# A change to a kernel

A Trainium2 kernel in Tile. Each change is traced through the code before it is run; then its result is given, and at the end why.

## The inputs

From the reference program:

~~~python
D_MODEL = 1024
BATCH = 1
SEQ = 512
DEPTH = 2
HEAD_DIM = 64
ATTN_HEADS = 8
ATTN_KV_HEADS = 2
ATTN_GROUP = ATTN_HEADS // ATTN_KV_HEADS
WINDOW = 128
ATTN_BLOCK = 128
ROPE_THETA = 10000.0
RET_HEADS = 4
RET_DK = 64
RET_DV = 64
RET_CHUNK = 128
GLA_HEADS = 4
GLA_DK = 32
GLA_DV = 64
GLA_CHUNK = 64
GLA_GATE_RANK = 16
GLA_GATE_NORMALIZER = 16.0
EPS = 1e-6
ATTN_W = ATTN_HEADS * HEAD_DIM
RET_W = RET_HEADS * RET_DV
GLA_W = GLA_HEADS * GLA_DV
D_MIX = ATTN_W + RET_W + GLA_W
IN_SIZES = (
    ATTN_HEADS * HEAD_DIM, ATTN_KV_HEADS * HEAD_DIM, ATTN_KV_HEADS * HEAD_DIM, ATTN_W,
    RET_HEADS * RET_DK, RET_HEADS * RET_DK, RET_HEADS * RET_DV, RET_W,
    GLA_HEADS * GLA_DK, GLA_HEADS * GLA_DK, GLA_HEADS * GLA_DV, GLA_W,
    GLA_GATE_RANK,
)
D_IN = sum(IN_SIZES)
IN_SPLITS = [int(s) for s in np.cumsum(IN_SIZES)[:-1]]
GRID_W = 64
CTX_LEN = 256
Q_BLOCK = 128
NEG_INF = -1e30
A_Q_HEADS = 8
A_KV_HEADS = 2
A_GROUP = A_Q_HEADS // A_KV_HEADS
B_HEADS = 8
def setup_inputs(seed=0):
    out = dict(first_inputs(seed))
    for name, value in second_inputs(seed + 1).items():
        if name != "x":
            out[name + "_2"] = value
    return out
def setup_inputs(seed=0):
    import zlib
    import numpy as np
    out = dict(_drawn_inputs(seed))
    spreads = {}
    factors = {'b_mod': 2.86,
     'pre_norm_gain': 3.553,
     'post_norm_gain': 6.371,
     'attn_sinks': 8.0,
     'gla_gate_b': 8.0,
     'gla_norm_gain': 8.0,
     'ev_sink_2': 8.0,
     'ev_q_norm_2': 6.237,
     'od_qk_norm_2': 8.0,
     'od_lambda_2': 8.0,
     'od_subln_2': 2.746}
    for name, (base, spread) in spreads.items():
        noise = np.random.default_rng([zlib.crc32(name.encode()), seed]).standard_normal(out[name].shape)
        drawn = base * np.exp(spread * noise) if base else spread * noise
        out[name] = __import__('jax').numpy.asarray(drawn.astype(out[name].dtype))
    for name, factor in factors.items():
        out[name] = (out[name] * factor).astype(out[name].dtype)
    return out
~~~

## The kernel

This version passes the check below. Parts that the changes do not touch are left out, as marked.

~~~python
import math
from contextlib import ExitStack
from functools import partial
import numpy as np
import concourse.bass as bass
import concourse.tile as tile
from concourse import mybir
from concourse._compat import with_exitstack
F32 = mybir.dt.float32
F32R = mybir.dt.float32r
I32 = mybir.dt.int32
U8 = mybir.dt.uint8
# ... lines 13 to 17 left out
D = 1024
KD = D // 128
S = 512
NT = S // 128
CL = 256
NCT = CL // 128
TK = S + CL
# ... lines 25 to 27 left out
HGROUPS = [(0, 8), (8, 8), (16, 6)]
# ... lines 29 to 88 left out
def _consts():
# ... lines 90 to 121 left out
    dec = np.zeros((128, 4, S))
# ... lines 123 to 129 left out
    ph = np.repeat([math.pi / 2, 0.0], 64).astype(np.float32)
# ... lines 131 to 147 left out
class Net:
    def __init__(self, ctx, tc, I, out):
        self.tc, self.nc, self.I, self.out = tc, tc.nc, I, out
        p = lambda name, **kw: ctx.enter_context(tc.tile_pool(name=name, bufs=1, **kw))
        self.common = self.cp = p("const")
        self.sb = p("work")
        self.ps = p("psum", space=PSUM)
# ... lines 155 to 161 left out
    def phase(self, name):
        return self.tc.tile_pool(name=self.name(name), bufs=1, side="right", reuse_waits="tile")
    def tl(self, pool, shape, dt, tag, bufs):
        return pool.tile(shape, dt, tag=tag, bufs=bufs, name=self.name(tag))
    def pg(self, shape, dt=F32):
        return self.tl(self.sb, shape, dt, "pg", 10)
    def rp(self, shape, dt=F32):
        return self.tl(self.sb, shape, dt, "rp", 9)
    def sm(self, shape, dt=F32):
        return self.tl(self.sb, shape, dt, "sm", 24)
    def area(self, pool, name, **bufs):
        return lambda kind, shape, dt=F32: self.tl(pool, shape, dt, name + kind, bufs[kind])
    def bank(self, shape, tag="b"):
        return self.tl(self.ps, shape, F32, tag, 2)
    def wide(self):
        return self.tl(self.ps, [128, 2, 512], F32, "s", 2)
    def oy1(self, T):
        if T == S:
            return self.tl(self.sb, [128, 4, T], F32, "oy", 2)
        return self.tl(self.c2, [128, 4, T], F32, "oc", 2)
    def oy(self, T):
        return [self.oy1(T) for _ in range(2)]
    def new_h(self, T, pool=None):
        if T == S:
            return tuple(self.tl(self.sb, [128, KD, T], F32R, t, 1) for t in ("hh", "hl"))
        t = self.tl(self.sb if pool is None else pool, [128, 2, KD, T], F32R, "hh" if pool is None else "hc", 1)
        return t[:, 0], t[:, 1]
    def const(self, name, shape, dt=F32, src=None):
        t = self.cp.tile(shape, dt, tag=name, name=name)
        self.nc.sync.dma_start(t, self.I[name] if src is None else src)
        return t
    def const_r(self, t, shape, name):
        r = self.cp.tile(shape, F32R, tag=name, name=name)
        self.nc.vector.tensor_copy(r, t)
# ... lines 196 to 202 stand in the diff
            s = min(live, key=lambda s: s[2] / s[1])
            try:
                next(s[0])
                s[2] += 1
            except StopIteration as e:
                live.remove(s)
                if s is first:
# ... lines 210 to 217 stand in the diff
            next(b)
            if last is not None:
                self.steps(last)
                yield
            last = b
        self.steps(last)
        yield
    def chain(self, *gens):
        for g in gens:
            yield from g
# ... lines 228 to 230 left out
    def tick(self):
        if self.bg is None:
            return
        self.due += self.rate
        while self.due >= 1 and self.bg is not None:
            self.due -= 1
            if next(self.bg, self) is self:
                self.bg = None
    def drain(self):
        if self.bg is not None:
# ... lines 241 to 245 left out
    def mm(self, out, lhsT, rhs, start, stop):
        self.nc.tensor.matmul(out, lhsT, rhs, start=start, stop=stop)
    def mms(self, out, pairs):
        for i, (a, b) in enumerate(pairs):
            self.mm(out, a, b, i == 0, i == len(pairs) - 1)
    def lo(self, out, src, hi, scale=1.0, eng="pool"):
# ... lines 252 to 255 left out
    def split(self, src, hi, lo, scale=1.0, eng="pool"):
# ... lines 257 to 261 left out
    def split_ps(self, src, hi, lo, scale=1.0):
        self.split(src, hi, lo, scale, "dve")
    def weights(self, src, n):
# ... lines 265 to 267 left out
        hi = self.tl(self.sb, [128, 1024], F32R, "wh", 2)
        lo = self.tl(self.sb, [128, 1024], F32R, "wl", 2)
# ... lines 270 to 272 left out
        return hi, lo
    lo_cycle = 3
    def dense(self, src, h, T, ks=range(KD), tag="d"):
        hi, lo = self.weights(src, len(ks) * 128)
        ps = self.bank([128, T], tag)
        pairs = []
        for i, k in enumerate(ks):
            w = slice(i * 128, i * 128 + 128)
            pairs += [(hi[:, w], h[0][:, k, :]), (hi[:, w], h[1][:, k, :])]
        for i, k in enumerate(ks):
            pairs += [(lo[:, i * 128:i * 128 + 128], h[0][:, k, :])]
        self.mms(ps, pairs)
        return ps
    def dense_tok(self, src, h, T, n, per):
        nt = T // 128
        acc = [self.wide() for _ in range(-(-nt // 2))]
        views = [acc[t // 2][:, t % 2, :n] for t in range(nt)]
        for k0 in range(0, KD, per):
            m = min(per, KD - k0)
            hi, lo = self.weights(src[:, k0:k0 + m, :].rearrange("p k c -> p (k c)"), m * n)
            for t in range(nt):
                tok = slice(t * 128, t * 128 + 128)
                for i in range(m):
                    w = slice(i * n, i * n + n)
                    k = k0 + i
                    self.mm(views[t], h[0][:, k, tok], hi[:, w], k == 0, False)
                    self.mm(views[t], h[1][:, k, tok], hi[:, w], False, False)
                    self.mm(views[t], h[0][:, k, tok], lo[:, w], False, k == KD - 1)
        return views
    def three(self, ps, w, hs):
        pairs = []
        for (wh, wl), (hh, hl) in zip(w, hs):
            pairs += [(wh, hh), (wh, hl), (wl, hh)]
        self.mms(ps, pairs)
        return ps
    def rstd_cols(self, sq_tiles, T, groups, width, add=False):
        nc = self.nc
        nt = T // 128
        groups, add = (self.ones_col, True) if groups is None else (groups, add)
        per = groups.shape[-1]
        n = per if add else per * len(sq_tiles)
# ... lines 314 to 320 stand in the diff
        ms = self.sm([128, nt, n])
        nc.vector.tensor_scalar(ms, ps, 1.0 / width, EPS, op0=ALU.mult, op1=ALU.add)
        r = self.sm([128, nt, n])
        nc.gpsimd.tensor_tensor(r, ms, self.mhalf[:, None, :].to_broadcast([128, nt, n]), op=ALU.pow)
        return r
    def spread(self, cols, T, reps=None):
        nt = T // 128
        ps = self.bank([128, T])
        if reps is None:
            src = lambda t: cols[:, t, :].to_broadcast([128, 128])
        else:
            n = 128 // reps
            rep = self.rp([128, nt, n, reps])
            self.nc.vector.tensor_copy(rep, cols[:, :, :, None].to_broadcast([128, nt, n, reps]))
            src = lambda t: rep[:, t].rearrange("p a b -> p (a b)")
        for t in range(nt):
            self.nc.tensor.transpose(ps[:, t * 128:t * 128 + 128], src(t), self.ident)
        return ps
    def square(self, x, T):
# ... lines 340 to 345 stand in the diff
        self.nc.scalar.copy(o, r)
        return o
    def prenorm(self, *a, **kw):
        return self.run_through(self.prenorm_steps(*a, **kw))
    def run_through(self, g):
        while True:
            try:
                next(g)
            except StopIteration as e:
                return e.value
# ... lines 356 to 362 stand in the diff
            nc.vector.scalar_tensor_tensor(t, x[:, k, :], gain[:, k:k + 1], r, op0=ALU.mult, op1=ALU.mult)
            if k % 2:
                nc.scalar.activation(h[0][:, k, :], t, AF.Identity, bias=shift[:, k:k + 1])
# ... lines 366 to 374 left out
    def postnorm_steps(self, x, y, ysq, T, gain):
        nc = self.nc
        r = self.rstd(ysq, T)
        for k in range(KD):
            t = self.rp([128, T])
# ... lines 380 to 382 left out
    def boundary(self, y, ysq, xsrc, gain, nxt, xdst):
        nc = self.nc
        with self.phase("x") as ph:
            x = ph.tile([128, KD, S], F32, name=self.name("x"))
# ... lines 387 to 389 left out
            if y is not None:
                yield from self.postnorm_steps(x, y, ysq, S, gain)
            if xdst is not None:
# ... lines 393 to 395 left out
            if nxt is not None:
                return (yield from self.prenorm_steps(x, S, *nxt))
    def proj(self, f, ps, y, sq, T, first=True, last=True):
        nc = self.nc
        dst = y[f // 4][:, f % 4, :]
        if first:
            nc.scalar.copy(dst, ps)
        else:
            nc.vector.tensor_add(dst, ps, dst)
        if not last:
            return None
        t = self.square(dst, T)
        if sq is None or f == KD - 1:
            return (sq or []) + [t]
        nc.gpsimd.tensor_add(sq[0], sq[0], t)
        return sq
# ... lines 412 to 419 left out
    def mods_new(self, bias, groups, vecs, name):
        cp = self.common
        outs = [cp.tile([128, n * KD], F32, tag=f"{name}{i}", name=f"{name}{i}") for i, (_, n) in enumerate(vecs)]
        b = cp.tile([128, groups * KD], F32, tag=name + "b", name=name + "b")
        self.nc.sync.dma_start(b, bias)
        return outs, b, vecs
# ... lines 426 to 435 stand in the diff
                    nc.sync.dma_start(raw, wsrc[g, k, :, half * 512:half * 512 + 512])
                    for i in use:
                        v = vecs[i][0][:, k:k + 1]
                        if k == 0:
# ... lines 440 to 451 stand in the diff
        return t
    def gain2(self, gain, gate, name):
        t = self.common.tile([128, KD], F32, tag=name, name=name)
        self.nc.vector.tensor_tensor(t, gain, gate, op=ALU.mult)
        return t
    def rope(self, f1, f2, tab, T, scale=1.0):
        nc = self.nc
        out = []
        if tab is None:
            for f in (f1, f2):
                hi, lo = self.rp([128, T], F32R), self.rp([128, T])
                self.split_ps(f(), hi, lo, scale)
                out.append((hi, lo))
# ... lines 465 to 467 left out
        a, b = self.rp([128, T]), self.rp([128, T])
# ... lines 469 to 471 left out
        c, d = self.rp([128, T]), self.rp([128, T])
# ... lines 473 to 476 left out
        for x in (a, c):
            hi = self.rp([128, T], F32R)
            self.split(x, hi, x, scale, "dve")
            out.append((hi, x))
        return out
    def rope_both(self, x, tab, T):
        nc = self.nc
        hi, m = self.rp([128, T], F32R), self.rp([128, T])
        if tab is None:
# ... lines 486 to 488 left out
        w = self.rp([128, T])
# ... lines 490 to 496 left out
    def put(self, dst, src):
        self.nc.sync.dma_start(dst, src if src.dtype == F32 else src.bitcast(F32))
    def get(self, dst, src):
        self.nc.sync.dma_start(dst.bitcast(F32), src)
    def q_put(self, scr, pieces, h0, n=4, r=32):
# ... lines 502 to 505 left out
    def k_put(self, scr, pieces, h0, c0, T, n=4):
        for xi, parts in enumerate(pieces):
            for hl, t in enumerate(parts):
                dst = scr[hl, xi * 32:xi * 32 + 32, h0:h0 + n, c0:c0 + T]
                self.put(dst.rearrange("r h t -> h r t"), t)
    def k_put_both(self, scr, parts, c0, T):
        for hl, t in enumerate(parts):
            for xi in range(2):
                dst = scr[hl, xi * 32:xi * 32 + 32, 0:2, c0:c0 + T]
# ... lines 515 to 517 left out
        for hl in range(2):
# ... lines 519 to 527 left out
    def vsplit(self, ps, heads):
        t = self.tl(self.vp, [128, heads, 2, 64], F32R, f"v{heads}", 4)
        src = ps.rearrange("p (h d) -> p h d", d=64)
        self.split_ps(src, t[:, :, 0, :], t[:, :, 1, :])
        return t
    def softmax(self, at, sp, sink=None, want_sums=False):
# ... lines 534 to 542 left out
        P = []
# ... lines 544 to 562 left out
    def pv(self, P, kts, vpairs):
        nc = self.nc
        n = len(P) * 128
        o = self.bank([128, n], "d")
        for kt, key in kts:
            pt = self.bank([128, n])
            for m in range(len(P)):
                nc.tensor.transpose(pt[:, m * 128:m * 128 + 128], P[m][:, kt * 128:kt * 128 + 128], self.ident)
            hl = self.pg([128, n], F32R), self.pg([128, n], F32R)
            self.split_ps(pt, *hl)
            vs = vpairs(key)
            for i, (v, part) in enumerate(vs):
                self.mm(o, v, hl[part], kt == kts[0][0] and i == 0, kt == kts[-1][0] and i == len(vs) - 1)
        return o
    def halves(self, ps, dst, T, r=None):
        nc = self.nc
        t = self.pg([64, T])
        nc.scalar.copy(t, ps[64:128])
        if r is None:
            for d, sel in dst:
                nc.vector.tensor_add(d, sel(ps[0:64]), sel(t))
            return
        rs = self.pg([64, T])
        nc.scalar.copy(rs, self.spread(r[:, :, None], T)[0:64])
        nc.vector.tensor_add(t, ps[0:64], t)
        for d, sel in dst:
            nc.gpsimd.tensor_tensor(d, sel(t), sel(rs), op=ALU.mult)
    def heads_out(self, ps, o, g, b, r):
        dst = []
# ... lines 592 to 598 left out
        nc.scalar.activation(t, ps, AF.Tanh, scale=0.5)
        nc.vector.scalar_tensor_tensor(t, t, 1.0, ps, op0=ALU.add, op1=ALU.mult)
# ... lines 601 to 610 left out
    def split_o(self, o, T, h, ks=range(KD)):
# ... lines 612 to 614 left out
    def out_proj(self, wsrc, h, T, y0=None, done=()):
        y, sq = [self.oy1(T) if y0 is None else y0, self.oy1(T)], None
        for f in range(KD):
            ks = range(KD) if f >= 4 or not done else [k for k in range(KD) if k not in done]
            ps = self.dense(wsrc[f, :, ks[0]:ks[-1] + 1].rearrange("p k c -> p (k c)"), h, T, ks, "db"[f % 2])
            sq = self.proj(f, ps, y, sq, T, len(ks) == KD)
            yield
        return y, sq
    def out_head(self, wsrc, h, T, y0, ks):
        for f in range(4):
            ps = self.dense(wsrc[f, :, ks[0]:ks[-1] + 1].rearrange("p k c -> p (k c)"), h, T, ks)
            self.proj(f, ps, [y0], None, T, True, False)
            yield
    def result(self, g):
        return self.weave((g, 1))
    def angles(self):
        nc, I = self.nc, self.I
# ... lines 632 to 660 left out
    def load_angles(self, tab):
        out = []
        for i, t in enumerate(tab):
            d = self.tl(self.vp, [128, S], F32, f"tab{i}", 1)
            for h in range(4):
                self.nc.sync.dma_start(d[32 * h:32 * h + 32], t)
            out.append(d)
        return out
    def load_tab(self, src, T):
        out = []
        for i in range(2):
            d = self.tl(self.vp, [128, T], F32, f"tab{i}", 1)
            self.nc.sync.dma_start(d, src[:, i, :T])
            out.append(d)
        return out
    def gla(self, q, k, gv, ga, l, o, ph):
        nc = self.nc
        gw, gb = self.gw[l], self.gb[l]
        lg = self.bank([128, NT, 128])
        for t in range(NT):
            self.mm(lg[:, t, :], ga[:, t * 128:t * 128 + 128], gw, True, False)
            self.mm(lg[:, t, :], self.ones_row, gb, False, True)
        e = self.pg([128, NT, 128])
# ... lines 684 to 687 left out
        la = [self.tl(ph, [128, NT, 128], F32R, f"la{i}", 1) for i in range(2)]
        self.split(e, *la, 1.0 / 16.0)
        acc = self.tl(self.sb, [128, 4, S], F32, "oy", 2)
        A = [acc[:, t, :].rearrange("p (h i) -> p h i", h=4) for t in range(NT)]
        for t in range(NT):
            nc.gpsimd.memset(A[t], 0.0)
        HT = 2
        qblk = [[self.tl(ph, [128, HT, 4, 128], F32R, f"qb{i}{j}", 1) for i in range(2)] for j in range(2)]
        for qb in qblk:
            for q_ in qb:
                for t in range(HT):
                    nc.vector.tensor_copy(q_[:, t], A[0])
# ... lines 700 to 706 stand in the diff
                ps = self.bank([128, 3, 128])
                self.mms(ps.rearrange("p l t -> p (l t)"), [(la[0][:, t, :], w), (la[1][:, t, :], w)])
                if p == 2 and t in (1, 2):
                    nc.vector.tensor_copy(tot[:, t - 1:t], ps[:, 1, 127:128])
                nc.scalar.activation(f[:, t], ps, AF.Exp)
                if p == 2 and t in (0, 3):
                    i = t // 3
                    nc.scalar.activation(fx[:, i, :], ps[:, 2 - i, :], AF.Exp, bias=tot[:, i:i + 1])
            return f
        v4 = lambda a: a.rearrange("p (t i) -> p t i", i=128)
        N2 = HT * 128
        count = [0]
        def level(zk, zq):
            kh, kl = self.pg([128, N2], F32R), self.pg([128, N2], F32R)
            self.split(zk, kh, kl)
            qb = qblk[count[0] % 2]
            count[0] += 1
            for h in range(4):
                r = slice(32 * h, 32 * h + 32)
                if h % 2:
                    nc.vector.tensor_copy(qb[0][r, :, h, :], v4(zq[r]))
                else:
                    nc.scalar.copy(qb[0][r, :, h, :], v4(zq[r]))
                self.lo(qb[1][r, :, h, :], v4(zq[r]), qb[0][r, :, h, :], eng="dve" if h % 2 else "pool")
            return kh, kl, qb
        def pair(lv, jk, jq):
            kh, kl, qb = lv
            ps = self.bank([128, 4, 128])
            c = slice(jk * 128, jk * 128 + 128)
            fl = lambda a: a.rearrange("p h t -> p (h t)")
            self.mms(fl(ps), [(kh[:, c], fl(qb[0][:, jq])), (kh[:, c], fl(qb[1][:, jq])), (kl[:, c], fl(qb[0][:, jq]))])
            return ps
        def prod(parts):
            z = self.pg([128, N2])
            zv = v4(z)
            for i, x, f in parts:
# ... lines 743 to 764 stand in the diff
                    prod([(0, qv[:, 2], pre[:, 2]), (1, qv[:, 3], fx[:, 1])]))]
        where = {(0, 1): (0, 0, 0), (2, 3): (0, 1, 1), (0, 2): (1, 0, 0), (0, 3): (1, 0, 1), (1, 2): (1, 1, 0),
                 (1, 3): (1, 1, 1)}
        acc = [self.wide() for _ in range(2)]
        for jt in range(NT):
            for i0 in range(jt - jt % 2, NT, 2):
                its = range(max(i0, jt), i0 + 2)
                n = len(its) * 128
                hl = [self.tl(ph, [128, 4, n], F32R, "A", 2) for _ in range(2)]
                for x, it in enumerate(its):
                    w = slice(x * 128, x * 128 + 128)
                    if it == jt:
                        self.split(A[jt], hl[0][:, :, w], hl[1][:, :, w])
                    else:
                        i, ck, cq = where[jt, it]
                        self.split_ps(pair(lv[i], ck, cq), hl[0][:, :, w], hl[1][:, :, w])
                q0 = its[0] * 128
                for h in range(4):
                    v = gv[jt][:, h].rearrange("p a d -> p (a d)")
                    for i in range(2):
                        self.mm(acc[h // 2][:, h % 2, q0:q0 + n], v, hl[i][:, h, :],
                                jt == 0 and i0 == 0 and i == 0, jt == NT - 1 and i == 1)
# ... lines 787 to 803 stand in the diff
            self.mms(ps, [(kk[:, c], q[:, jt * 128:]) for kk in k])
            p = self.pg([128, n])
            nc.vector.tensor_tensor(p, ps, dec[:, :n], op=ALU.mult)
# ... lines 807 to 828 stand in the diff
            for m in range(4):
                qq = q[m][:, b * 128:b * 128 + 128]
                self.mms(sp[:, m, :], [(qq, kh[:, kc]), (qq, kl[:, kc]), (self.ident_r, self.amask[:, min(b, 1), :])])
# ... lines 832 to 855 stand in the diff
            for g in range(2):
                self.q_put(aq, self.rope(partial(fm, 7 + 2 * g), partial(fm, 8 + 2 * g), tab, S, 0.125), 4 * g)
                yield
# ... lines 859 to 868 stand in the diff
            nc.scalar.copy(k, fm(1))
            gv, ga = [], []
            for v in self.dense_tok(I["w_tok_a"][l], h, S, 272, 3):
                gv.append(self.vsplit(v[:, 0:256], 4))
                t = self.sm([128, 16])
                nc.scalar.copy(t, v[:, 256:272])
                ga.append(t)
            gt = self.bank([16, S])
            for t in range(NT):
# ... lines 878 to 901 stand in the diff
        self.ident_r = self.const_r(self.ident, [128, 128], "ident_r")
        self.blk = self.const("blk", [128, 7])
        self.ones_col = self.blk[:, 6:7]
# ... lines 905 to 914 left out
    def setup1(self):
        nc, I = self.nc, self.I
# ... lines 917 to 930 left out
        self.sink1 = self.const("sink1", [128, 16], src=I["attn_sinks"].to_broadcast([128, 16]))
        self.gla_gain = self.const("gla_gain", [128, 2])
        self.gw, self.gb = [], []
        for l in range(2):
            self.gw.append(self.const(f"gw{l}", [16, 128], src=I["gla_gate_w"][l]))
            self.gb.append(self.const(f"gb{l}", [1, 128], src=I["gla_gate_b"][l:l + 1]))
# ... lines 937 to 943 left out
        nc, I = self.nc, self.I
# ... lines 945 to 986 left out
    def latent(self, fs, T, gains):
        nc = self.nc
        xs = []
# ... lines 990 to 995 left out
        for i, (x, g) in enumerate(zip(xs, gains)):
            nc.vector.scalar_tensor_tensor(x, x, g, r, op0=ALU.mult, op1=ALU.mult)
            hl = [self.tl(self.vp, [128, T], F32R, f"lat{i}{p}", 1) for p in range(2)]
# ... lines 999 to 1001 left out
    def even_project(self, h, T, c0, rope):
        nc, I = self.nc, self.I
# ... lines 1004 to 1018 left out
        def latent():
            (ck,) = self.latent([partial(fm, 6)], T, [self.mla_gain[:, 2:3]])
            hi, lo = self.weights(I["ev_w_ukv"], 1024)
# ... lines 1022 to 1040 left out
            hi, lo = self.rp([32, T], F32R), self.rp([32, T])
# ... lines 1042 to 1055 left out
            sb = 96 ** -0.5
# ... lines 1057 to 1072 left out
    def even_window(self, at, qs, va, vac, o):
        def blocks():
            for g in range(2):
                kh, kl = self.k_get(at, self.eka, g, 0, TK)
# ... lines 1077 to 1079 left out
        def block(g, b, kh, kl, q):
            t0, t1 = max(b - 1, 0), min(b + 1, NT - 1)
            n = (t1 - t0 + 1) * 128
            loc = slice(CL + t0 * 128, CL + t0 * 128 + n)
            mask = self.bmask[:, 128 if b == 0 else 0:][:, :n]
            def score(m):
                w = self.wide()
                qq = q[m][:, b * 128:b * 128 + 128]
                self.mms(w[:, 0, 512 - n:], [(qq, kh[:, loc]), (qq, kl[:, loc]), (self.ident_r, mask)])
                self.mms(w[:, 1, :CL], [(qq, kh[:, :CL]), (qq, kl[:, :CL])])
                return w.rearrange("p a c -> p (a c)")[:, 512 - n:512 + CL]
            P, r = self.softmax(at, [partial(score, m) for m in range(4)], self.sink2[:, 4 * g:4 * g + 4])
            yield
            kts = [(i, va[t0 + i]) for i in range(n // 128)] + [(n // 128 + i, vac[i]) for i in range(NCT)]
            ps = self.pv(P, kts, lambda v: [(v[:, g].rearrange("p a d -> p (a d)"), i) for i in range(2)])
            self.heads_out(ps, o, g, b, r)
        return self.lagged(blocks())
    def even_ctx_window(self, at, qs, vac, o):
# ... lines 1098 to 1103 left out
        def block(g, b, kh, kl, q):
            sp = self.wide().rearrange("p a (c n) -> p (a c) n", c=2)
            for m in range(4):
                qq = q[m][:, b * 128:b * 128 + 128]
                self.mms(sp[:, m, :], [(qq, kh), (qq, kl)])
            P, r = self.softmax(at, sp, self.sink2[:, 4 * g:4 * g + 4])
            yield
            ps = self.pv(P, [(i, vac[i]) for i in range(NCT)],
                         lambda v: [(v[:, g].rearrange("p a d -> p (a d)"), i) for i in range(2)])
            self.heads_out(ps, o, g, b, r)
# ... lines 1114 to 1120 left out
    def even_latent(self, at, sc, T, K, o):
# ... lines 1122 to 1125 left out
        def block(hd):
            kh, kl = self.k_get(at, self.ekn, hd, 0, K)
            qn = self.q_get(at, sc["qn"], hd, T)
            qp = at("q", [128, T], F32R)
            for d in range(2):
                self.get(qp[d * 64:d * 64 + 64], sc["qp"][:, hd, :])
            v = at("v", [128, K // 128, 128], F32R)
            self.get(v, self.evb[:, :K // 128, hd, :])
            def score(t):
                tok = slice(t * 128, t * 128 + 128)
                return self.scores([(qn[:, tok], kh), (qn[:, tok], kl), (qp[:, tok], kp)], K)
            P, r = self.softmax(at, [partial(score, t) for t in range(nt)])
            yield
            ps = self.pv(P, [(i, i) for i in range(K // 128)], lambda i: [(v[:, i, :], a) for a in range(2)])
            self.halves(ps, [(o[64 * (hd % 2):64 * (hd % 2) + 64, hd // 2, :], lambda a: a)], T, r)
        return self.lagged(block(hd) for hd in range(8))
    def qknorm(self, fs, T, gains):
        nc = self.nc
        xs, sq = [], []
# ... lines 1145 to 1167 left out
    def odd_project(self, h, T, c0, rope):
        nc, I = self.nc, self.I
# ... lines 1170 to 1174 left out
        def values(i):
            for t, v in enumerate(self.dense_tok(I[f"od_w_tok{i}"], h, T, 384 - 128 * i, 2 + 2 * i)):
                hl = self.rp([128, 2, 2, 128], F32R)
                src = v[:, 0:256].rearrange("p (h d) -> p h d", h=2)
                self.split_ps(src, hl[:, 0], hl[:, 1])
                self.put(self.ovd[:, c0 // 128 + t, :, 2 * i:2 * i + 2, :].rearrange("p a h d -> p a (h d)"),
                         hl.rearrange("p a h d -> p a (h d)"))
                if i == 0:
                    vc = self.rp([128, 2, 2, 64], F32R)
                    src = v[:, 256:384].rearrange("p (g d) -> p g d", g=2)
                    self.split_ps(src, vc[:, :, 0], vc[:, :, 1])
                    self.put(self.ovc[:, c0 // 128 + t], vc.rearrange("p g a d -> p g (a d)"))
            yield
# ... lines 1188 to 1201 left out
    def odd_gqa(self, at, qs, o):
        def blocks():
            for g in range(2):
                kh, kl = self.k_get(at, self.okc, g, 0, TK)
# ... lines 1206 to 1210 left out
        def block(g, b, kh, kl, v, q):
            score = lambda m: self.scores([(q[m][:, b * 128:b * 128 + 128], k) for k in (kh, kl)], TK)
            P, r = self.softmax(at, [partial(score, m) for m in range(4)])
            yield
            ps = self.pv(P, [(i, i) for i in range(TK // 128)], lambda i: [(v[:, i, :], a) for a in range(2)])
            self.heads_out(ps, o, g, b, r)
        return self.lagged(blocks())
    def odd_diff(self, at, qs, o):
        nc = self.nc
        def block(h):
# ... lines 1221 to 1225 left out
            A = []
            rn = self.sm([128, NT])
            for t in range(NT):
                tok = slice(t * 128, t * 128 + 128)
                score = lambda j: self.scores([(q[j][:, tok], kk) for kk in k[j]], TK)
                P, r, sums = self.softmax(at, [partial(score, j) for j in range(2)], want_sums=True)
# ... lines 1232 to 1243 left out
            r = self.rstd([self.square(x, S)], S, 128)
            nc.vector.scalar_tensor_tensor(o[:, h, :], x, self.subln, r, op0=ALU.mult, op1=ALU.mult)
        return self.lagged(block(h) for h in range(4))
    def ffn(self, l, h, T, hid_new):
        nc, I = self.nc, self.I
        wi, wo = I["ffn_w_in"], I["ffn_w_out"]
        y, sq = self.oy(T), None
        for gi, (j0, n) in enumerate(HGROUPS):
# ... lines 1252 to 1258 left out
            for f in range(KD):
                ps = self.dense(wo[l, f, :, j0:j0 + n].rearrange("p k c -> p (k c)"), hid, T, range(n), "db"[f % 2])
                sq = self.proj(f, ps, y, sq, T, gi == 0, gi == len(HGROUPS) - 1)
                yield
        return y, sq
# ... lines 1264 to 1274 left out
    def run(self):
        nc, I = self.nc, self.I
        self.setup()
        m1 = self.mod1
        x1, x2, x3, x4 = (self.scr([128, KD, S], f"x{i}") for i in range(4))
        with self.phase("c1") as self.c1:
            self.mp = self.c1
            self.steps(self.mods(m1[0], I["w_mod"][0], (1, 0)))
            self.setup1()
# ... lines 1284 to 1297 stand in the diff
            m, mc = self.mods2(0, *ada[0][0])
            xc = self.c2.tile([128, KD, CL], F32, name="xc")
# ... lines 1300 to 1306 stand in the diff
                                   (self.chain(winc(), latc()), 8))
                oc = self.oy(CL)
                sc, va, win, lat = self.even_project(h, S, CL, True)
                with self.phase("ctxa") as ph:
                    at = self.area(ph, "c", kp=1, k=4, q=8, v=2, p=8)
                    self.weave((self.chain(self.even_ctx_window(at, scc["q"], vac, oc[0]),
                                           self.even_latent(at, scc, CL, CL, oc[1])), 12),
                               (win(), 4))
                o = self.oy(S)
                with self.phase("win") as ph:
                    at = self.area(ph, "e", k=2, q=5, p=9)
                    self.weave((self.even_window(at, sc["q"], va, vac, o[0]), 8), (lat(), 7))
            with self.phase("cf") as cf:
                def context():
                    yc, sqc = yield from self.out_proj(I["ev_w_out"], self.split_o(oc, CL, self.new_h(CL, cf)), CL)
# ... lines 1322 to 1324 left out
                    def hid():
                        t = self.tl(cf, [128, 2, KD, CL], F32R, "hid", 1)
                        return t[:, 0], t[:, 1]
                    yc, sqc = yield from self.ffn(0, hc, CL, hid)
                    self.postnorm(xc, yc, sqc, CL, mc[3])
                rest = context()
                with self.phase("lat") as ph:
                    at = self.area(ph, "e", kp=1, k=2, q=2, v=1, p=4)
                    self.weave((self.even_latent(at, sc, S, TK, o[1]), 8), (rest, 45), until=True)
                y, sq = self.result(self.out_proj(I["ev_w_out"], self.split_o(o, S, self.new_h(S)), S))
                h = self.weave((self.boundary(y, sq, x2, m[1], m[2], x3), 18), (rest, 12))
            with self.phase("ffn") as ph:
                self.mp = ph
                self.background(self.mods(ada[1], I["ada_w"][1], (1, 0, 2, 4, 3, 5)), 2.2)
                hid = lambda: [self.tl(ph, [128, KD, S], F32R, "hid", 2) for _ in range(2)]
                y, sq = self.result(self.ffn(0, h, S, hid))
# ... lines 1341 to 1343 left out
            with self.phase("ctx") as self.vp:
# ... lines 1345 to 1348 left out
        with self.phase("odd") as ph:
# ... lines 1350 to 1359 left out
            y0 = self.oy1(S)
# ... lines 1361 to 1364 left out
        y, sq = self.result(self.out_proj(I["od_w_out"], h, S, y0, range(4)))
        h = self.result(self.boundary(y, sq, x4, m[1], m[2], x1))
        with self.phase("ffn") as ph:
            hid = lambda: [self.tl(ph, [128, KD, S], F32R, "hid", 2) for _ in range(2)]
            y, sq = self.result(self.ffn(1, h, S, hid))
        self.result(self.boundary(y, sq, x1, m[3], None, self.out))
def _layout(a):
    f1, (ta, tb) = _block1_cols()
    sq = np.arange(D).reshape(KD, 128)
# ... lines 1374 to 1416 left out
def kernel(**inputs):
# ... lines 1418 to 1421 left out
    I = {k: nc.dram_tensor(f"in_{k}", v.shape, mybir.dt.from_np(v.dtype), kind="ExternalInput").ap()
# ... lines 1423 to 1429 left out
~~~

## The check

Each version is built for the chip and then run in the instruction-level simulator with its race detector on. The run must end, and the outputs must be finite and agree with the reference within bounds. A version can fail by a data race, a semaphore race, a deadlock, NaN or inf, wrong values, a read of memory that it has not written, or a refusal by the build. The simulator fills memory that was never written with NaN and refuses most reads of bytes that still belong to an earlier tile. Tile gives a tile its slot at its first write; tiles of one tag take their slots in the order in which the code first writes them, while other ready work may be reordered; a deadlock over slots is found when the kernel is built. The race detector takes semaphore waits and drains, with what follows from them, as order. Queue order serves between TensorE's matmuls and transposes, except in the row-tile case below; on another engine it does not order a compute instruction's write after an earlier compute instruction's read, whatever the distance. It also counts as data races, when nothing orders them, two engines on one PSUM bank and 32-partition quadrant, reads included; two matmuls from different row tiles of one tiling mode into one bank and quadrant; and two Pool instructions in which different Q7 cores both read or both write the same 16 partitions, the cores being counted from each operand's start partition. A wait on an engine's compute instruction covers its earlier compute instructions. Most reads of SBUF or PSUM bytes last written under another tensor's name are refused, padding included.

## Change 1, to the kernel above

~~~diff
--- before.py
+++ after.py
@@ -196,7 +196,7 @@
         return r
     def scr(self, shape, name):
         return self.dr.tile(shape, F32, tag=name, name=name)
-    def weave(self, *streams, until=False):
+    def woven(self, *streams, until=False):
         live = [[g, n, 0] for g, n in streams]
         first, result = live[0], None
         while live:
@@ -210,8 +210,16 @@
                     result = e.value
                     if until:
                         break
+            yield
+        return result
+    def weave(self, *streams, until=False):
+        g = self.woven(*streams, until=until)
+        while True:
+            try:
+                next(g)
+            except StopIteration as e:
+                return e.value
             self.tick()
-        return result
     def lagged(self, blocks):
         last = None
         for b in blocks:
@@ -314,7 +322,6 @@
         ps = self.bank([128, nt, n])
         m = len(sq_tiles)
         for i, sq in enumerate(sq_tiles):
-            sq = sq() if callable(sq) else sq
             for t in range(nt):
                 o = ps[:, t, :] if add else ps[:, t, i * per:(i + 1) * per]
                 self.mm(o, sq[:, t * 128:t * 128 + 128], groups, i + t == 0, (i, t) == (m - 1, nt - 1))
@@ -340,6 +347,15 @@
         sq = self.rp([128, T])
         self.nc.scalar.activation(sq, x, AF.Square)
         return sq
+    def square_sums(self, xs, T):
+        out = []
+        for i, x in enumerate(xs):
+            sq = self.square(x, T)
+            if i < 2 or i == len(xs) - 1:
+                out.append(sq)
+            else:
+                (self.nc.gpsimd if i % 2 else self.nc.vector).tensor_add(out[i % 2], out[i % 2], sq)
+        return out
     def rstd(self, sq, T, width=D):
         r = self.spread(self.rstd_cols(sq, T, None, width), T)
         o = self.rp([128, T])
@@ -356,7 +372,7 @@
     def prenorm_steps(self, x, T, gain, shift, pool=None):
         nc = self.nc
         n = x.shape[1]
-        r = self.rstd([partial(self.square, x[:, k, :], T) for k in range(n)], T)
+        r = self.rstd(self.square_sums([x[:, k, :] for k in range(n)], T), T)
         h = self.new_h(T, pool)
         for k in range(n):
             t = self.rp([128, T])
@@ -426,10 +442,18 @@
     def mods(self, m, wsrc, groups):
         nc = self.nc
         outs, b, vecs = m
+        def finish(g, half, acc):
+            for i, a in acc.items():
+                ps = self.bank([128, 4])
+                for f in range(4):
+                    self.mm(ps[:, f:f + 1], a[:, f * 128:f * 128 + 128], self.ones_col, True, True)
+                w = slice(g * KD + half * 4, g * KD + half * 4 + 4)
+                nc.vector.tensor_add(outs[i][:, w], ps, b[:, w])
+        last = None
         for g in groups:
             use = [i for i, (_, n) in enumerate(vecs) if g < n]
             for half in range(2):
-                acc = {i: self.tl(self.mp, [128, 512], F32, "wm", 2) for i in use}
+                acc = {i: self.tl(self.mp, [128, 512], F32, "wm", 4) for i in use}
                 for k in range(KD):
                     raw = self.tl(self.mp, [128, 512], F32, "mr", 3)
                     yield
@@ -440,12 +464,11 @@
                             nc.vector.tensor_scalar(acc[i], raw, v, None, op0=ALU.mult)
                         else:
                             nc.vector.scalar_tensor_tensor(acc[i], raw, v, acc[i], op0=ALU.mult, op1=ALU.add)
-                for i in use:
-                    ps = self.bank([128, 4])
-                    for f in range(4):
-                        self.mm(ps[:, f:f + 1], acc[i][:, f * 128:f * 128 + 128], self.ones_col, True, True)
-                    w = slice(g * KD + half * 4, g * KD + half * 4 + 4)
-                    nc.vector.tensor_add(outs[i][:, w], ps, b[:, w])
+                    if k == 3 and last is not None:
+                        finish(*last)
+                        last = None
+                last = g, half, acc
+        finish(*last)
     def gain1(self, gain, scale, name):
         t = self.common.tile([128, KD], F32, tag=name, name=name)
         self.nc.vector.scalar_tensor_tensor(t, scale, 1.0, gain, op0=ALU.add, op1=ALU.mult)
@@ -700,7 +723,7 @@
         tot = self.sm([128, 2])
         fx = self.tl(ph, [128, 2, 128], F32, "fx", 1)
         def factors(p):
-            f = self.tl(ph, [128, NT, 3, 128], F32, "f", 2)
+            f = self.tl(ph, [128, NT, 3, 128], F32, "f", 1)
             late = []
             w = self.gla_w[:, p * 3:p * 3 + 3, :].rearrange("p l t -> p (l t)")
             for t in (1, 2, 0, 3):
@@ -743,22 +766,23 @@
                 nc.gpsimd.tensor_tensor(zv[:, i], x, f, op=ALU.mult)
             return z
         qv, kv = v4(q), v4(k)
-        f = None
-        for lvl in (7, 0, 1, 2, 3, 4, 5, 6):
-            if lvl < 7 and lvl % 3 == 0:
-                f = factors(lvl // 3)
+        fs = {}
+        def diagonal(lvl, t0):
+            if 0 <= lvl < 7 and lvl % 3 == 0 and t0 == 0:
+                fs[0] = factors(lvl // 3)
             m = self.gla_mask[:, lvl, None, :].to_broadcast([128, 4, 128])
-            for t0 in range(0, NT, HT):
-                ts = slice(t0, t0 + HT)
-                if lvl == 7:
-                    lv = level(k[:, t0 * 128:t0 * 128 + N2], q[:, t0 * 128:t0 * 128 + N2])
-                else:
-                    fl = f[:, ts, lvl % 3, :]
-                    every = slice(0, HT)
-                    lv = level(prod([(every, kv[:, ts], fl)]), prod([(every, qv[:, ts], fl)]))
-                for t in range(HT):
-                    nc.vector.copy_predicated(A[t0 + t], m, pair(lv, t, t))
-                yield
+            ts = slice(t0, t0 + HT)
+            if lvl == 7:
+                lv = level(k[:, t0 * 128:t0 * 128 + N2], q[:, t0 * 128:t0 * 128 + N2])
+            else:
+                fl = fs[0][:, ts, lvl % 3, :]
+                every = slice(0, HT)
+                lv = level(prod([(every, kv[:, ts], fl)]), prod([(every, qv[:, ts], fl)]))
+            yield
+            for t in range(HT):
+                nc.vector.copy_predicated(A[t0 + t], m, pair(lv, t, t))
+        yield from self.lagged(diagonal(lvl, t0) for lvl in (7, 0, 1, 2, 3, 4, 5, 6) for t0 in range(0, NT, HT))
+        f = fs[0]
         pre, suf = f[:, :, 1, :], f[:, :, 2, :]
         lv = [level(prod([(slice(0, 2), kv[:, 0::2], suf[:, 0::2])]), prod([(slice(0, 2), qv[:, 1::2], pre[:, 1::2])])),
               level(prod([(0, kv[:, 0], fx[:, 0]), (1, kv[:, 1], suf[:, 1])]),
@@ -787,17 +811,19 @@
                 yield
         for h in range(4):
             self.halves(acc[h // 2][:, h % 2, :], [(o[h // 2][64 * (h % 2):64 * (h % 2) + 64], lambda a: a)], S)
-    def retention(self, at, qscr, kscr, rv, o):
-        nc = self.nc
+    def retention(self, at, qscr, kscr, vscr, o):
+        nc = self.nc
+        accs = []
         def blocks():
             for h in range(4):
                 q, k = self.q_get(at, qscr, h, S), self.k_get(at, kscr, h, 0, S)
                 dec = at("q", [128, S])
                 nc.sync.dma_start(dec, self.I["decay"][:, h])
-                acc = []
+                v = at("v", [128, NT, 128], F32R)
+                self.get(v, vscr[:, :, h, :])
                 for jt in range(NT):
-                    yield block(h, jt, q, k, dec, acc)
-        def block(h, jt, q, k, dec, acc):
+                    yield block(h, jt, q, k, dec, v)
+        def block(h, jt, q, k, dec, v):
             n = S - jt * 128
             ps = self.bank([128, n])
             c = slice(jt * 128, jt * 128 + 128)
@@ -807,22 +833,24 @@
             hi, lo = self.pg([128, n], F32R), self.pg([128, n], F32R)
             self.split(p, hi, lo)
             yield
-            if jt == 0:
-                acc.append(self.bank([128, S], "d"))
-            w = rv[jt][:, h].rearrange("p a d -> p (a d)")
-            self.mm(acc[0][:, jt * 128:], w, hi, jt == 0, False)
-            self.mm(acc[0][:, jt * 128:], w, lo, False, jt == NT - 1)
+            if jt == 0 and h % 2 == 0:
+                accs.append(self.wide())
+            acc = accs[-1][:, h % 2, :]
+            self.mm(acc[:, jt * 128:], v[:, jt, :], hi, jt == 0, False)
+            self.mm(acc[:, jt * 128:], v[:, jt, :], lo, False, jt == NT - 1)
             if jt == NT - 1:
-                self.halves(acc[0], [(o[h // 2][64 * (h % 2):64 * (h % 2) + 64], lambda a: a)], S)
+                self.halves(acc, [(o[h // 2][64 * (h % 2):64 * (h % 2) + 64], lambda a: a)], S)
         return self.lagged(blocks())
-    def window1(self, at, qscr, kscr, av, sink, o):
+    def window1(self, at, qscr, kscr, vscr, sink, o):
         def blocks():
             for g in range(2):
                 kh, kl = self.k_get(at, kscr, g, 0, S)
                 q = [self.q_get(at, qscr, 4 * g + m, S) for m in range(4)]
+                v = at("v", [128, NT, 128], F32R)
+                self.get(v, vscr[:, :, g, :])
                 for b in range(NT):
-                    yield block(g, b, kh, kl, q)
-        def block(g, b, kh, kl, q):
+                    yield block(g, b, kh, kl, q, v)
+        def block(g, b, kh, kl, q, v):
             sp = self.wide().rearrange("p a (c n) -> p (a c) n", c=2)
             k0 = max(b - 1, 0) * 128
             kc = slice(k0, k0 + 256)
@@ -832,24 +860,34 @@
             P, r = self.softmax(at, sp, sink[:, 4 * g:4 * g + 4])
             yield
             kts = [(0, 0)] if b == 0 else [(0, b - 1), (1, b)]
-            ps = self.pv(P, kts, lambda t: [(av[t][:, g].rearrange("p a d -> p (a d)"), i) for i in range(2)])
+            ps = self.pv(P, kts, lambda t: [(v[:, t, :], i) for i in range(2)])
             self.heads_out(ps, o, g, b, r)
         return self.lagged(blocks())
     def layer1(self, l, h):
         nc, I = self.nc, self.I
         fm = lambda i, tag="d": self.dense(I["w_in"][l, i].rearrange("p k c -> p (k c)"), h, S, tag=tag)
-        ob = self.tl(self.sb, [128, 4, S], F32, "oy", 2)
+        ob = self.oy1(S)
         og, orr = [ob[:, 2], ob[:, 3]], [ob[:, 0], ob[:, 1]]
         rq, rk = self.scr([128, 4, S], f"rq{l}"), self.scr([2, 64, 4, S], f"rk{l}")
         aq, ak = self.scr([128, 8, S], f"aq{l}"), self.scr([2, 64, 2, S], f"ak{l}")
+        rv, av = self.scr([128, NT, 4, 128], f"rv{l}"), self.scr([128, NT, 2, 128], f"av{l}")
         gates = self.scr([128, KD, S], f"gate{l}")
-        rv, av = [], []
-        def project():
+        def values(v, n, dst):
+            hl = self.rp([128, n, 2, 64], F32R)
+            src = v.rearrange("p (h d) -> p h d", d=64)
+            self.split_ps(src, hl[:, :, 0, :], hl[:, :, 1, :])
+            self.put(dst, hl.rearrange("p h a d -> p h (a d)"))
+        def project1():
             tab = self.load_angles(self.rtab)
             self.q_put(rq, self.rope(partial(fm, 2), partial(fm, 3), tab, S), 0)
             yield
             self.k_put(rk, self.rope(partial(fm, 4), partial(fm, 5), tab, S), 0, 0, S)
             yield
+            for t, v in enumerate(self.dense_tok(I["w_tok_b"][l], h, S, 384, 2)):
+                values(v[:, 0:256], 4, rv[:, t])
+                values(v[:, 256:384], 2, av[:, t])
+            yield
+        def project2():
             tab = self.load_angles(self.atab)
             self.k_put_both(ak, self.rope_both(fm(6), tab, S), 0, S)
             yield
@@ -859,10 +897,6 @@
             for i in range(8):
                 self.put(gates[:, (6, 7, 4, 5, 0, 1, 2, 3)[i], :], self.silu2(fm(11 + i), S))
                 yield
-            for v in self.dense_tok(I["w_tok_b"][l], h, S, 384, 2):
-                rv.append(self.vsplit(v[:, 0:256], 4))
-                av.append(self.vsplit(v[:, 256:384], 2))
-            yield
         with self.phase("gla") as ph:
             q, k = (self.tl(ph, [128, S], F32, "q", 2) for _ in range(2))
             nc.scalar.activation(q, fm(0), AF.Copy, scale=32 ** -0.5)
@@ -878,24 +912,28 @@
                 nc.tensor.transpose(gt[:, t * 128:t * 128 + 128], ga[t], self.ident)
             gaT = self.pg([16, S])
             nc.scalar.copy(gaT, gt)
-            self.weave((self.gla(q, k, gv, gaT, l, og, ph), 22), (project(), 14))
+            at = self.area(ph, "r", k=2, q=2, v=1)
+            self.weave((self.gla(q, k, gv, gaT, l, og, ph), 26),
+                       (self.chain(project1(), self.woven((project2(), 11), (self.retention(at, rq, rk, rv, orr), 16))), 30))
         self.headnorm(og, self.gla_gain[:, l:l + 1])
-        oa = self.tl(self.sb, [128, 4, S], F32, "oy", 2)
-        with self.phase("mix") as ph:
-            ra = self.area(ph, "r", k=4, q=4)
-            wa = self.area(ph, "w", k=3, q=7, p=12)
-            self.weave((self.retention(ra, rq, rk, rv, orr), 16),
-                       (self.window1(wa, aq, ak, av, self.sink1[:, l * 8:l * 8 + 8], oa), 8))
         self.headnorm(orr)
+        oa = self.oy1(S)
         h = self.new_h(S)
-        with self.phase("gate") as ph:
-            for k in (6, 7, 4, 5, 0, 1, 2, 3):
-                g = self.tl(ph, [128, S], F32, "g", 4)
+        def gated(ks):
+            for k in ks:
+                g = self.rp([128, S])
                 nc.sync.dma_start(g, gates[:, k, :])
                 src = oa[:, k, :] if k < 4 else ob[:, k - 4, :]
                 nc.vector.scalar_tensor_tensor(src, src, 0.5, g, op0=ALU.mult, op1=ALU.mult)
                 self.split(src, h[0][:, k, :], h[1][:, k, :], 1.0, "dve" if k % 2 else "pool")
-        return h
+        gated((6, 7, 4, 5))
+        y0 = self.oy1(S)
+        with self.phase("win") as ph:
+            at = self.area(ph, "w", k=4, q=6, v=2, p=10)
+            self.weave((self.window1(at, aq, ak, av, self.sink1[:, l * 8:l * 8 + 8], oa), 8),
+                       (self.out_head(I["w_out"][l], h, S, y0, range(4, 8)), 4))
+        gated(range(4))
+        return h, y0, range(4, 8)
     def setup(self):
         nc, I = self.nc, self.I
         self.ident = self.const("ident", [128, 128])
@@ -1284,14 +1322,14 @@
             h = self.result(self.boundary(None, None, I["x"], None, self.pre_mod1(0), None))
             self.background(self.chain(self.mods(m1[0], I["w_mod"][0], (2,)),
                                        self.mods(m1[1], I["w_mod"][1], (1, 0, 2))), 1.2)
-            h = self.layer1(0, h)
-            y, sq = self.result(self.out_proj(I["w_out"][0], h, S))
+            mix = self.layer1(0, h)
+            y, sq = self.result(self.out_proj(I["w_out"][0], mix[0], S, *mix[1:]))
             self.drain()
             h = self.result(self.boundary(y, sq, I["x"], self.post_mod1(0), self.pre_mod1(1), x1))
             c, cc = self.c2v
             ada = [self.mods_new(I["ada_b"][l], 6, [(c, 6), (cc, (6, 2)[l])], f"ada{l}") for l in range(2)]
             self.background(self.mods(ada[0], I["ada_w"][0], (1, 0, 2, 4, 3, 5)), 1.9)
-            h = self.layer1(1, h)
+            mix = self.layer1(1, h)
             self.drain()
         with self.phase("c2") as self.c2:
             self.setup2()
@@ -1300,7 +1338,7 @@
             nc.sync.dma_start(xc, I["ctx"])
             with self.phase("evp") as self.vp:
                 with self.phase("ctx") as ph:
-                    y, sq = self.result(self.out_proj(I["w_out"][1], h, S))
+                    y, sq = self.result(self.out_proj(I["w_out"][1], mix[0], S, *mix[1:]))
                     hc = self.prenorm(xc, CL, *mc[0], pool=ph)
                     scc, vac, winc, latc = self.even_project(hc, CL, 0, False)
                     h = self.weave((self.boundary(y, sq, x1, self.post_mod1(1), m[0], x2), 18),
~~~

### Trace

1. Hunks in order.
- `weave` becomes the generator `woven` plus a driver that ticks; trace order only.
- `rstd_cols` drops the callable form; `square_sums` and `prenorm_steps` build squares ahead, tag `rp` (9).
- `mods`: `wm` goes 2→4, `finish` (tag `b`) is delayed to k == 3 of the next half.
- `gla`: `f` goes 2→1, diagonal levels run through `lagged`; tags `pg` (10), `b`, `qblk`.
- `retention`: accumulator moves from `d` to `wide()` (tag `s`, 2 slots); values come from DRAM `rv`.
- `window1`: values come from DRAM `av`.
- `layer1`: `project1`, `project2` and `retention` are woven beside `gla`; a third `oy1` tile `y0`; `gated` uses `rp`.
- `run`: passes `y0` and `done` to `out_proj`.

2. Is the driver equivalent? `woven` yields after every trip and `weave` ticks once per yield, as before. `chain` uses `yield from`, so the nested `woven` gives one outer step per inner step.

3. `square_sums`, n = 8. Squares 0, 1 and 7 are kept; 2, 4, 6 are added into `out[0]` on VectorE, 3, 5 into `out[1]` on GpSimd. All eight are counted once. Allocations: eight squares, then `o` in `rstd`, which makes nine; the added squares release at once. All operands are SBUF fp32, legal for GpSimd.

4. `mods`. With two vectors, the previous half holds 2 `wm` tiles and the current half 2, matching 4 slots. The previous pair is read by `finish` at k == 3, before the following half first writes at k == 0. The trailing `finish(*last)` covers the last half, and `w` is computed from the saved `g, half`.

5. Does `f` with one slot block? `factors(1)` runs in the first half of block (3, 0). The last readers of the old `f` are the `prod` calls of block (2, 2), traced earlier; second halves read `kh`, `kl`, `qb` and not `f`. After the loop `fs[0]` is `factors(2)`, as the cross levels need.

6. Is `qb` overwritten early? `lagged` traces first(n), second(n−1), first(n+1). First(n+1) rewrites the `qblk` of n−1 after its `pair` reads. With `count` at 16, the cross levels use `qblk[0]` and `qblk[1]`, after `self.steps(last)`.

7. Tag `s` is the new pressure. PSUM holds `b` 2, `d` 2 and `s` 2×2 banks. `gla` takes both `s` slots with `acc = [self.wide() for _ in range(2)]`. Both are written in its first accumulation step (h = 0..3, `acc[h // 2]`) and are released only by the `halves` calls after the last step. Retention's wide tile lives from the second half of (h even, jt 0) to `halves` of (h odd, jt 3). The question is whether these lifetimes overlap in trace order.

8. Step counts. Stream A (`gla`, weight 26) after `next` number a:
- the diagonal `lagged` yields 15 + 1 = 16 times;
- the accumulation yields once per (jt, i0): jt 0 twice, jt 1 twice, jt 2 once, jt 3 once, 6 in all;
- 16 + 6 = 22 matches the old weight. The new weight of 26 exceeds it, and any yields at lines 684–687 are left out. The old code had the same 16 + 6 against 22, which points to no hidden yields, so 26 only sets pacing.

So step 17 first writes `acc`, and call 23 traces `halves`.

9. Stream B (weight 30): 3 steps of `project1`, then the inner weave. `min` picks the lower ratio, with ties going to A. A's step a+1 runs when a/26 ≤ b/30.
- Step 17 (a = 16) needs b ≥ 18.46, so b = 19.
- Call 23 (a = 22) needs b ≥ 25.4, so b = 26.

Gla's `acc` therefore spans B's steps 20 to 26.

10. Inner weave after b = 19: 16 inner steps, split 11:16 between p and r. Sequence (p, r): (1,0), (1,1), (1,2), (2,2), (2,3), (3,3), (3,4), (3,5), (4,5), (4,6), (5,6), (5,7), (5,8), (6,8), (6,9), (7,9). So r = 9.
Retention step r traces the first half of block r and the second half of block r−1.
- r = 1 writes the first wide tile W0; r = 8 finishes block 7 and releases W0.
- r = 9 runs the second half of block 8 (h = 2, jt = 0): `accs.append(self.wide())`, and W1 is written.

W1 is first written at inner step 15 (b = 18), before gla's step 17.

11. Slot state at gla step 17. W1 holds one slot until `halves` for h = 3, at r = 16. `acc[0]` takes the slot freed by W0. `acc[1]` needs W1 released. At b = 26 the inner count is 23, so r is about 14; W1's final matmuls (r = 16) are traced after all of gla. Tile may reorder ready work, so this alone is not a cycle. It becomes one if retention's remaining work needs something that is stuck behind `acc[1]`.

12. What stalls behind `acc[1]`? Step 17 writes two `A` tiles `hl` (bufs 2), read by the matmuls into `acc[1]`, so they stay held. Step 18 (jt 0, i0 2) begins with `pair(...)`, which writes a `b` tile; its reader `split_ps` writes new `A` tiles, which wait for the held slots. For it = 2 and it = 3 there are two `pair` calls, so both `b` slots end up held by tiles whose readers wait on `A`.

13. Does retention need `b` afterwards? Each first half has `ps = self.bank([128, n])`, tag `b`. Step 18 (a = 17) runs at b ≥ 19.6, so b = 20, inner count 17, r = 10. Blocks 11 to 15 allocate `b` tiles later in code order than these two `pair` tiles, and tiles of one tag are first written in code order. The two `pair` outputs need only `lv`, so they get both slots. The cycle is: block 11's `ps` waits for `b`; `b` waits for `split_ps` into `A`; `A` waits for matmuls into `acc[1]`; `acc[1]` waits for W1; W1 waits for blocks 11 to 15. This cycle would go if W1 were written after step 17 or were finished before step 18.

14. Remaining places.
- `dense_tok` in `project1` takes both `s` slots at b = 3 and `values` releases them, before W0.
- `rv[:, t]` is [128, 4, 128] against `hl` (h, a·d = 128); `put` precedes `get` in trace order under the same tile name.
- Tag `oy` (2): `ob`, `oa`, then `y0` waits for `ob`, whose last reads are in `gated((6, 7, 4, 5))`. The second `y` waits for `oa`, released by `gated(range(4))`.
- `out_proj` with `done = range(4, 8)` uses ks 0..3 for f < 4 and adds onto `y0`.
- The space total of phase `gla` cannot be formed from the printed lines; `f` saves 6 KiB while the `r` area adds tiles.

15. Weighing. The cycle of step 13 follows from printed weights and tag order, holds on every schedule, and would be found at build time. A space refusal in phase `gla` is possible but not shown. The forecast is a deadlock over the `s`, `A` and `b` slots.

Verdict before the run: it deadlocks (chance of passing: 10 in 100).

### Result

The version deadlocked.

~~~text
DeadlockException: Deadlock detected!
Tile tab0_974_4417 (needed by I-4418, InstDMACopy from kernel.py::689) is waiting for a slot of tag 'tab0' of pool 'c1_4' (bufs=1); all of that tag's slots are held by tab0_893_3978.
Tile tab1_975_4422 (needed by I-4423, InstDMACopy from kernel.py::689) is waiting for a slot of tag 'tab1' of pool 'c1_4' (bufs=1); all of that tag's slots are held by tab1_894_3983.
Tile rq_497_2306 (needed by I-2307, InstDMACopy from kernel.py::523) is waiting for a slot of tag 'rq' of pool 'gla_81' (bufs=2); all of that tag's slots are held by rq_408_1933, rq_411_1941.
Tile rk_498_2308 (needed by I-2309, InstDMACopy from kernel.py::523) is waiting for a slot of tag 'rk' of pool 'gla_81' (bufs=2); all of that tag's slots are held by rk_409_1935, rk_410_1938.
Tile rv_501_2316 (needed by I-2317, InstDMACopy from kernel.py::523) is waiting for a slot of tag 'rv' of pool 'gla_81' (bufs=1); all of that tag's slots are held by rv_412_1943.
Tile s_459_2140 (needed by I-2155, InstMatmult from kernel.py::255) is waiting for a slot of tag 's' of pool 'psum' (bufs=2); all of that tag's slots are held by s_438_2047, s_458_2139.
Tile A_470_2179 (needed by I-2185, InstTensorCopy from kernel.py::266) is waiting for a slot of tag 'A' of pool 'gla_81' (bufs=2); all of that tag's slots are held by A_460_2141, A_461_2142.
Tile b_474_2203 (needed by I-2204, InstMatmult from kernel.py::255) is waiting for a slot of tag 'b' of pool 'psum' (bufs=2); all of that tag's slots are held by b_472_2181, b_473_2187.
Tile mr_925_4163 (needed by I-4164, InstDMACopy from kernel.py::460) is waiting for a slot of tag 'mr' of pool 'c1_4' (bufs=3); all of that tag's slots are held by mr_892_3977, mr_909_4073, mr_910_4077.
Tile wm_890_3975 (needed by I-4071, InstTensorScalarPtr from kernel.py::464) is waiting for a slot of tag 'wm' of pool 'c1_4' (bufs=4); all of that tag's slots are held by wm_394_1881, wm_448_2103, wm_490_2279, wm_532_2445.
[cut]
~~~

## Trying a fix

Steps 10 to 13 found this: s_459_2140 is `acc[1]`, behind W1 (s_438_2047) and `acc[0]` (s_458_2139); A_470_2179 and b_474_2203 wait behind it. Retention must hold no `s` slot beside `gla`. The list is cut at its end.

~~~diff
--- before.py
+++ after.py
@@ -834,7 +834,7 @@
             self.split(p, hi, lo)
             yield
-            if jt == 0 and h % 2 == 0:
-                accs.append(self.wide())
-            acc = accs[-1][:, h % 2, :]
+            if jt == 0:
+                accs.append(self.bank([128, S], "d"))
+            acc = accs[-1]
             self.mm(acc[:, jt * 128:], v[:, jt, :], hi, jt == 0, False)
             self.mm(acc[:, jt * 128:], v[:, jt, :], lo, False, jt == NT - 1)
~~~

Each head now holds one `d` bank until its `halves`, so both `s` slots are free for `gla`. `project2` keeps the other `d` slot; it needs neither `pg` nor `b` in the printed lines, and retention needs no `rp`. In code order `pg` peaks at about nine of ten. PSUM size is unchanged. The left-out lines of `rope`, and the SBUF totals of phases `gla` and `win`, remain the risk. Chance of passing: 77 in 100.

The patched version passed the check.

The run confirms that the slot deadlock is gone and that the feared trouble in `rope` and in the space totals did not show; the patched version was not run on a chip. The patch cures the fault. That retention must hold no `s` slot beside `gla` was stricter than the fault asks: W0 was released before gla's step 17 and blocked nothing, and only W1 stood in the way of `acc[1]`. The patch gives up one `s` tile shared by two heads and leaves `project2` one `d` slot while a head accumulates; the weaving beside `gla` stays. The other hunks were not tested alone.

## Why change 1 failed

The rule comes from the check and the message: a tile gets its slot at its first write, tiles of one tag in code order, and keeps it until its last access. Before the change `retention` ran after `gla`, in phase `mix`, and accumulated on tag `d`, so gla's `acc = [self.wide() for _ in range(2)]` had both `s` slots.

On a chip. The build stops while the instructions are being ordered, so no program exists and nothing reaches a chip.

The trace in hindsight. Step 13 decided it, on steps 7 to 12. The counts recompute: b = 19, 20, 26; r = 9 at inner step 15, 10 at 17, 14 at 23. The printed `b` waiter is likely `ps = self.bank([128, 4])` of `finish`, ticked between gla's step 18 and block 11; step 13 left it out, and block 11's `ps` comes later in the order of that tag.

Step 8 guessed that the left-out lines hold no yield; the tile order `s_438`, `s_458`, `b_472` to `b_474` agrees. Step 13's remark on where W1 would have to be written or finished was not run. Step 14's space doubt is settled: the patched version keeps the `r` area and builds. The `mods`, `f` and `oy` changes stand in the patched version.

To carry over. When a change weaves two streams together or moves a long-lived accumulator to another tag, count the tiles of each tag alive at once in trace order against `bufs`. If one must wait, follow what it holds up and check whether the holder's remaining work needs a later slot of a tag that is thereby stuck.
